# A change to a kernel

A Trainium2 kernel in Tile for eight cores. Each change is traced through the code before it is run; then its result is given, and at the end why.

## The inputs

From the reference program:

~~~python
D_MODEL = 1024
BATCH = 1
SEQ = 2048
DEPTH = 1
CHUNK = 64
QBLOCK = 128
EPS = 1e-6
D_MIX_A = D_MODEL
HGRN_EXPAND = 128
HGRN_HEADS = D_MIX_A // HGRN_EXPAND
HGRN_DK = HGRN_EXPAND
HGRN_DV = D_MIX_A // HGRN_HEADS
D_MIX_B = D_MODEL
SB_HEAD_DIM = 64
SB_HEADS = D_MIX_B // SB_HEAD_DIM
D_MIX = D_MIX_A + D_MIX_B
IN_WIDTHS = (HGRN_HEADS * HGRN_DK, HGRN_HEADS * HGRN_DK, D_MIX_A, D_MIX_A,
             D_MIX_B, D_MIX_B, D_MIX_B, D_MIX_B)
D_IN = sum(IN_WIDTHS)
IN_OFFSETS = tuple(int(v) for v in np.cumsum(IN_WIDTHS)[:-1])
kernel_name = "hybrid_hgrn2_stickbreaking_adaln_trunk"
_drawn_inputs = setup_float32
def setup_float32(seed: int = 0) -> dict:
    key = jax.random.key(0)
    ks = jax.random.split(key, 12)
    f32 = jnp.float32
    x = jax.random.normal(ks[0], (BATCH, SEQ, D_MODEL), f32)
    c = jax.random.normal(ks[1], (BATCH, D_MODEL), f32)
    w_ada = jax.random.normal(ks[2], (DEPTH, D_MODEL, 3 * D_MODEL), f32) * (0.5 * D_MODEL ** -0.5)
    b_ada = jax.random.normal(ks[3], (DEPTH, 3 * D_MODEL), f32) * 0.01
    norm_g = 1.0 + 0.01 * jax.random.normal(ks[4], (DEPTH, D_MODEL), f32)
    w_in = jax.random.normal(ks[5], (DEPTH, D_MODEL, D_IN), f32) * D_MODEL ** -0.5
    lb_logits = jax.random.normal(ks[6], (DEPTH, HGRN_HEADS * HGRN_DK), f32)
    hgrn_norm_g = 1.0 + 0.01 * jax.random.normal(ks[7], (DEPTH, HGRN_DV), f32)
    sb_norm_g = 1.0 + 0.01 * jax.random.normal(ks[8], (DEPTH, SB_HEAD_DIM), f32)
    w_out = jax.random.normal(ks[9], (DEPTH, D_MIX, D_MODEL), f32) * D_MIX ** -0.5
    final_g = 1.0 + 0.01 * jax.random.normal(ks[10], (D_MODEL,), f32)
    return {"x": x, "c": c, "w_ada": w_ada, "b_ada": b_ada, "norm_g": norm_g,
            "w_in": w_in, "lb_logits": lb_logits, "hgrn_norm_g": hgrn_norm_g,
            "sb_norm_g": sb_norm_g, "w_out": w_out, "final_g": final_g}
def setup_float32(seed=0):
    import zlib
    import numpy as np
    out = dict(_drawn_inputs(seed))
    spreads = {}
    factors = {'b_ada': 7.178, 'norm_g': 8.0, 'hgrn_norm_g': 8.0, 'sb_norm_g': 8.0, 'final_g': 5.845}
    for name, (base, spread) in spreads.items():
        noise = np.random.default_rng([zlib.crc32(name.encode()), seed]).standard_normal(out[name].shape)
        drawn = base * np.exp(spread * noise) if base else spread * noise
        out[name] = __import__('jax').numpy.asarray(drawn.astype(out[name].dtype))
    for name, factor in factors.items():
        out[name] = (out[name] * factor).astype(out[name].dtype)
    return out
def setup_inputs():
    return {k: jnp.asarray(v).astype(jnp.bfloat16) for k, v in setup_float32(0).items()}
~~~

## The kernel

This version passes the check below.

~~~python
import numpy as np
import ml_dtypes
from contextlib import ExitStack
import concourse.bass as bass
from concourse import mybir
F32 = mybir.dt.float32
BF = mybir.dt.bfloat16
FR = mybir.dt.float32r
U16 = mybir.dt.uint16
QDT = FR
A = mybir.ActivationFunctionType
O = mybir.AluOpType
EPS = 1e-6
D = 1024
S = 2048
GROUPS = [list(range(8))]
SLOT_BLOCK = [4, 5, 6, 2, 1, 0, 3, 7]
BQ, BK, BV, AI, AF, AQ, AG, BG = range(8)
ZMAX = 43.0
PRI = 40
LEVELS = [1, 2, 4, 8, 16, 32, 64]
def input_shard_spec():
    sh = ("core_a", "core_b", "hbm")
    return {"w_ada": (None, None, sh), "b_ada": (None, sh)}
def _constants():
    r = np.arange(128)
    ident = np.eye(128)
    tneg = -(r[:, None] >= r[None, :]).astype(np.float32)
    oneg = -np.ones((128, 128))
    mska = (r[None, :] >= r[:, None]).astype(np.float32)
    bneg = -30000.0 * np.eye(128)
    on128 = np.full((128, 128), 1.0 / 128)
    on64 = np.kron(np.eye(2), np.full((64, 64), 1.0 / 64))
    masks = [np.eye(128)]
    for h in LEVELS:
        n = r // (2 * h)
        right = (r // h) % 2
        m = (n[:, None] == n[None, :]) & (right[:, None] == 0) & (right[None, :] == 1)
        masks.append(m)
    pair = np.kron(np.ones((2, 2)), np.eye(64))
    return np.concatenate([ident, pair, tneg, oneg, mska, bneg, on128, on64] + masks, axis=1).astype(np.float32)
def kernel(tc, ins, outs):
    nc = tc.nc
    out = outs[0]
    x, w_in, w_out = ins["x"], ins["w_in"], ins["w_out"]
    pid = nc.sync.partition_id()
    consts_np = _constants().astype(ml_dtypes.bfloat16)
    nconst = consts_np.shape[1]
    cdram = nc.inline_tensor(np.ascontiguousarray(consts_np[:, 256:]), name="consts_tab")
    idram = nc.inline_tensor(np.ascontiguousarray(consts_np[:, :256]), name="ident_tab")
    with ExitStack() as es:
        cp = es.enter_context(tc.sbuf_pool(name="const", bufs=1))
        big = es.enter_context(tc.sbuf_pool(name="big", bufs=6))
        wk = es.enter_context(tc.sbuf_pool(name="work", bufs=2))
        sbp = es.enter_context(tc.sbuf_pool(name="sbp", bufs=4))
        pj = es.enter_context(tc.psum_pool(name="pj", bufs=2))
        pz = es.enter_context(tc.psum_pool(name="pz", bufs=5))
        po = es.enter_context(tc.psum_pool(name="po", bufs=1))
        nc.scalar.preload_act_table_set("natural_log_exp_and_others")
        craw = cp.tile([128, 8], BF, name="craw")
        nc.sync.dma_start(out=craw[:], in_=ins["c"][0, :].rearrange("(p k) -> p k", k=8))
        brow = cp.tile([1, 384], BF, name="brow")
        nc.scalar.dma_start(out=brow[:], in_=ins["b_ada"][0:1, :])
        wada = cp.tile([128, 8, 384], BF, name="wada", tag="fTw")
        nc.sync.dma_start(out=wada[:], in_=ins["w_ada"][0].rearrange("(p k) n -> p k n", k=8))
        xt = []
        for g in range(2):
            t = cp.tile([128, D], BF, name=f"xt{g}", tag=f"xt{g}")
            for u in range(2):
                nc.sync.dma_start(out=t[u * 64:(u + 1) * 64, :],
                                  in_=x[0, bass.ds(pid * 64 + (2 * g + u) * 512, 64), :])
            xt.append(t)
        cst = cp.tile([128, nconst], BF, name="cst")
        nc.scalar.dma_start(out=cst[:, 0:256], in_=idram[:, :])
        grow = cp.tile([16, 128], BF, name="grow")
        nc.scalar.dma_start(out=grow[0:8, :], in_=ins["norm_g"][0, :].rearrange("(k p) -> k p", p=128))
        nc.scalar.dma_start(out=grow[8:9, :], in_=ins["hgrn_norm_g"][0:1, :])
        nc.scalar.dma_start(out=grow[9:10, 0:64], in_=ins["sb_norm_g"][0:1, :])
        nc.scalar.dma_start(out=grow[9:10, 64:128], in_=ins["sb_norm_g"][0:1, :])
        nc.sync.dma_start(out=cst[:, 256:], in_=cdram[:, :])
        frow = cp.tile([1, D], BF, name="frow")
        nc.scalar.dma_start(out=frow[:], in_=ins["final_g"][:].unsqueeze(0))
        W = cp.tile([128, 8, 8, 128], BF, name="W")
        def load_w(s):
            nc.sync.dma_start(
                out=W[:, :, s, :],
                in_=w_in[0, :, bass.ds(pid * 128 + SLOT_BLOCK[s] * 1024, 128)].rearrange("(k p) n -> p k n", p=128),
            )
        def gate_w(s, src):
            nc.gpsimd.tensor_copy(out=W[0:1, 0, s, 0:1], in_=src)
            load_w(s)
        wo = {}
        def load_wo(a, rh, gate):
            t = big.tile([128, 4, D], BF, name=f"wo{a}{rh}", tag="big")
            if gate is not None:
                nc.gpsimd.tensor_copy(out=t[0:1, 0, 0:1], in_=gate)
            r0 = a * 1024 + rh * 512
            nc.sync.dma_start(out=t[:], in_=w_out[0, r0:r0 + 512, :].rearrange("(r p) n -> p r n", p=128))
            wo[a, rh] = t
        def C(i):
            return cst[:, i * 128:(i + 1) * 128]
        ident, pairc, tneg, oneg, mska, bneg, on128, on64 = [C(i) for i in range(8)]
        def bank(name="pjt"):
            return pj.tile([128, 512], F32, name=name, tag="pjt")
        epst = cp.tile([128, 1], F32, name="epst")
        nc.vector.memset(epst[:], EPS)
        one1 = cp.tile([1, 128], BF, name="one1")
        nc.vector.memset(one1[:], 1.0)
        def sigmoid_from_exp(sig, e):
            nc.scalar.activation(sig, e, A.Ln, bias=1.0)
            nc.scalar.activation(sig, sig, A.Exp, scale=-1.0)
        ee = cp.tile([128, 8], F32, name="ee")
        ec = cp.tile([128, 8], F32, name="ec")
        nc.vector.tensor_scalar(out=ee[:], in0=craw[:], scalar1=-ZMAX, scalar2=None, op0=O.max)
        nc.scalar.activation(ee[:], ee[:], A.Exp, scale=-1.0)
        sigmoid_from_exp(ec[:], ee[:])
        cact = cp.tile([128, 8], BF, name="cact")
        nc.vector.tensor_tensor(out=cact[:], in0=ec[:], in1=craw[:], op=O.mult)
        mp = bank("mp")
        for m in range(3):
            for k in range(8):
                nc.tensor.matmul(mp[:, m:m + 1], lhsT=wada[:, k, m * 128:(m + 1) * 128], rhs=cact[:, k:k + 1],
                                 start=(k == 0), stop=False)
            nc.tensor.matmul(mp[:, m:m + 1], lhsT=brow[0:1, m * 128:(m + 1) * 128], rhs=one1[0:1, 0:1],
                             start=False, stop=True)
        mine = cp.tile([128, 3], F32, name="mine")
        nc.vector.tensor_copy(mine[:], mp[:, 0:3])
        mod = cp.tile([128, 8, 3], F32, name="mod")
        modv = mod[:].rearrange("p r f -> p (r f)")
        hT = [big.tile([128, 8, 8, 64], BF, name=f"hT{t}", tag="big") for t in range(4)]
        XT = [[cp.tile([128, 2, 4, 64], BF, name=f"XT{g}{q}", tag=f"osend{2 * g + q}") for q in range(2)] for g in range(2)]
        identr = cp.tile([128, 128], FR, name="identr")
        nc.vector.tensor_copy(identr[:], ident)
        rcvs = [cp.tile([128, 8, 128], BF, name=f"rcv{t}") for t in range(3)]
        rcvs.append([cp.tile([128, 8, 64], BF, name=f"rcv3{a}") for a in range(2)])
        frs = [nc.dram_tensor(f"fr{t}", [1024, 512], BF) for t in range(2)]
        ces = ExitStack()
        cc = ces.enter_context(tc.collective(
            replica_groups=GROUPS, sems=14,
            shared_outs=[mod[:]] + [h[:] for h in hT] + [r[:] for r in rcvs[:3]]
            + [f[:, :] for f in frs]))
        sems = cc.sems
        cc.remote_dma_broadcast_einops(mod[:], mine[:], remote_sem=sems[0], repeat="R p f -> S p R f")
        cc.wait_inc(sems[0], 16, acquire=[mod[:]])
        for s_ in (BQ, BK):
            gate_w(s_, mine[0:1, 0:1])
        gps = bank("gps")
        nc.tensor.matmul(gps[:, 0:10], lhsT=grow[0:10, :], rhs=ident[0:10, 0:10], start=True, stop=True)
        gcol = cp.tile([128, 10], F32, name="gcol")
        nc.vector.tensor_copy(gcol[:], gps[:, 0:10])
        xns = []
        for g in range(2):
            junk = wk.tile([128, D], BF, name="junk", tag="junk", bufs=1)
            ss = wk.tile([128, 1], F32, name="ss")
            nc.scalar.activation(junk[:], xt[g][:], A.Square, accum_out=ss[:])
            nc.scalar.activation(ss[:], ss[:], A.Ln, bias=epst[:], scale=1.0 / D)
            nc.scalar.activation(ss[:], ss[:], A.Exp, scale=-0.5)
            xn = [sbp.tile([128, 512], FR, name="xn", tag=f"ac{g}{q}", bufs=1) for q in range(2)]
            for q in range(2):
                nc.vector.tensor_scalar(out=xn[q][:], in0=xt[g][:, q * 512:(q + 1) * 512], scalar1=ss[:],
                                        scalar2=None, op0=O.mult)
            xns.append(xn)
        s1 = cp.tile([128, 8], F32, name="s1")
        nc.vector.scalar_tensor_tensor(out=s1[:], in0=modv[:, 8:16], scalar=1.0, in1=gcol[:, 0:8],
                                       op0=O.add, op1=O.mult)
        for g in range(2):
            for q in range(2):
                tp = bank("tp")
                for kk in range(4):
                    nc.tensor.matmul(tp[:, kk * 128:(kk + 1) * 128], lhsT=xns[g][q][:, kk * 128:(kk + 1) * 128],
                                     rhs=identr[:], start=True, stop=True)
                for kk in range(4):
                    k = q * 4 + kk
                    dst = XT[g][q][:, :, kk, :]
                    src = tp[:, kk * 128:(kk + 1) * 128].rearrange("p (u t) -> p u t", u=2)
                    if q == 0:
                        nc.vector.tensor_scalar(out=dst, in0=src, scalar1=s1[:, k:k + 1], scalar2=modv[:, k:k + 1],
                                                op0=O.mult, op1=O.add)
                    else:
                        nc.scalar.activation(dst, src, A.Identity, bias=modv[:, k:k + 1], scale=s1[:, k:k + 1])
            for u in range(2):
                t = 2 * g + u
                for q in range(2):
                    cc.remote_dma_broadcast_einops(hT[t][:, :, 4 * q:4 * q + 4, :], XT[g][q][:, u, :, :],
                                                   remote_sem=sems[1 + 2 * t + q], repeat="R p k t -> S p R k t")
                for s_ in ((BV, AI), (BG, AF), (AQ, AG), ())[t]:
                    gate_w(s_, XT[g][1][0:1, u, 3, 63:64])
        for t in range(4):
            for q in range(2):
                cc.wait_inc(sems[1 + 2 * t + q], 16, acquire=[hT[t][:, :, 4 * q:4 * q + 4, :]])
        hg, sg = gcol[:, 8:9], gcol[:, 9:10]
        for g in range(2):
            xh = cp.tile([128, 2, 512], BF, name=f"xh{g}", tag=f"xt{g}")
            for u in range(2):
                for half in range(2):
                    nc.sync.dma_start(out=xh[half * 64:(half + 1) * 64, u, :],
                                      in_=x[0, bass.ds(pid * 64 + (2 * g + u) * 512, 64), half * 512:(half + 1) * 512])
            xt[g] = xh
        tnegr = cp.tile([128, 128], FR, name="tnegr")
        nc.vector.tensor_copy(tnegr[:], tneg)
        onegr = cp.tile([128, 128], FR, name="onegr")
        nc.vector.tensor_copy(onegr[:], oneg)
        pairf = cp.tile([128, 128], F32, name="pairf")
        nc.vector.tensor_copy(pairf[:], pairc)
        bqT = cp.tile([128, S], QDT, name="bqT")
        bkT = cp.tile([128, S], QDT, name="bkT")
        vi = cp.tile([128, 16, 256], BF, name="vi")
        fT = cp.tile([128, S], F32, name="fT", tag="fTw")
        kT = cp.tile([128, S], BF, name="kT")
        qT = cp.tile([128, S], BF, name="qT")
        gaT = cp.tile([128, S], BF, name="gaT")
        gbT = cp.tile([128, S], BF, name="gbT")
        def proj_T(slot, tg, evac, nrest=0):
            st = {}
            def part(k0):
                def f():
                    if k0 == 0:
                        st["ps"] = bank()
                    ps = st["ps"]
                    for k in range(k0, k0 + 4):
                        nc.tensor.matmul(ps[:].rearrange("p (r t) -> p r t", r=8), lhsT=W[:, k, slot, :],
                                         rhs=hT[tg][:, :, k, :], start=(k == 0), stop=(k == 7))
                    if k0 == 4:
                        st["rest"] = evac(ps)
                return f
            return [part(0), part(4)] + [lambda i=i: st["rest"][i]() for i in range(nrest)]
        def vi_unit(tg):
            st = {}
            def part(i):
                def f():
                    if i % 2 == 0:
                        st["ps"] = bank()
                    ps = st["ps"]
                    for k in range(8):
                        for u in range(2):
                            nc.tensor.matmul(ps[u * 64:(u + 1) * 64, (i % 2) * 256:(i % 2 + 1) * 256],
                                             lhsT=hT[tg][:, 2 * i + u, k, :],
                                             rhs=W[:, k, BV:AI + 1, :].rearrange("p a n -> p (a n)"),
                                             start=(k == 0), stop=(k == 7), skip_group_check=True)
                    if i % 2 == 1:
                        tb = tg * 4 + i - 1
                        nc.vector.tensor_copy(vi[:, tb:tb + 2, :], ps[:].rearrange("p (a n) -> p a n", a=2))
                return f
            return [part(i) for i in range(4)]
        def qkv(tg):
            sl = slice(tg * 512, (tg + 1) * 512)
            def evq(ps):
                nc.vector.tensor_scalar(out=bqT[:, sl], in0=ps[:], scalar1=0.125, scalar2=None, op0=O.mult)
            def evk(ps):
                nc.vector.tensor_copy(bkT[:, sl], ps[:])
            return proj_T(BQ, tg, evq) + proj_T(BK, tg, evk) + vi_unit(tg)
        def silu_proj(slot, tg, dst):
            sl = slice(tg * 512, (tg + 1) * 512)
            def ev(ps):
                xr = wk.tile([128, 512], BF, name="xr", bufs=2)
                nc.vector.tensor_scalar(out=xr[:], in0=ps[:], scalar1=-ZMAX, scalar2=None, op0=O.max)
                e = wk.tile([128, 512], BF, name="e_sig", bufs=2)
                def acts():
                    sig = wk.tile([128, 512], F32, name="sig", tag="f2k", bufs=3)
                    nc.scalar.activation(sig[:], xr[:], A.Exp, scale=-1.0)
                    nc.scalar.activation(sig[:], sig[:], A.Ln, bias=1.0)
                    nc.scalar.activation(e[:], sig[:], A.Exp, scale=-1.0)
                def mul():
                    nc.vector.tensor_tensor(out=dst[:, sl], in0=xr[:], in1=e[:], op=O.mult)
                return [acts, mul]
            return proj_T(slot, tg, ev, 2)
        def f_proj(tg):
            sl = slice(tg * 512, (tg + 1) * 512)
            def ev(ps):
                e = wk.tile([128, 512], F32, name="e_f", tag="f2k", bufs=3)
                nc.vector.tensor_scalar(out=e[:], in0=ps[:], scalar1=-ZMAX, scalar2=None, op0=O.max)
                def acts():
                    nc.scalar.activation(e[:], e[:], A.Exp, scale=-1.0)
                    sigmoid_from_exp(fT[:, sl], e[:])
                def mul():
                    nc.gpsimd.tensor_tensor(out=kT[:, sl], in0=fT[:, sl], in1=e[:], op=O.mult)
                return [acts, mul]
            return proj_T(AF, tg, ev, 2)
        def pipe(*units):
            n = max(2 * i + len(u) for i, u in enumerate(units))
            ticks = [[] for _ in range(n)]
            for i, u in enumerate(units):
                for k, f in enumerate(u):
                    ticks[2 * i + k].append(f)
            return [lambda fs=fs: [f() for f in fs] for fs in ticks]
        def bg(tg):
            return silu_proj(BG, tg, gbT)
        def aq(tg):
            return silu_proj(AQ, tg, qT)
        def ag(tg):
            return silu_proj(AG, tg, gaT)
        def gate_norm(ps, ones, gvec, gateT, tg, a, ftag):
            st = {}
            def square():
                sq = wk.tile([128, 512], BF, name="sq", tag="b1k" + ftag, bufs=1)
                nc.scalar.activation(sq[:], st["ob"][:], A.Square)
                st["sq"] = sq
            def mean():
                rs = bank("rs")
                nc.tensor.matmul(rs[:], lhsT=ones, rhs=st["sq"][:], start=True, stop=True)
                rstd = wk.tile([128, 512], F32, name="rstd", tag=ftag, bufs=2)
                nc.scalar.activation(rstd[:], rs[:], A.Ln, bias=epst[:])
                nc.scalar.activation(rstd[:], rstd[:], A.Exp, scale=-0.5)
                st["rstd"] = rstd
            def scale():
                on = wk.tile([128, 512], BF, name="on", tag="b1k" + ftag, bufs=1)
                nc.vector.scalar_tensor_tensor(out=on[:], in0=st["ob"][:], scalar=gvec, in1=st["rstd"][:], op0=O.mult,
                                               op1=O.mult)
                nc.vector.tensor_tensor(out=get_osend(tg, a)[:, :, 0:64] if tg == 3 else get_osend(tg, a)[:, :, a * 64:(a + 1) * 64],
                                        in0=on[:].rearrange("p (s t) -> p s t", s=8),
                                        in1=gateT[:, tg * 512:(tg + 1) * 512].rearrange("p (s t) -> p s t", s=8),
                                        op=O.mult)
            def copy():
                ob = wk.tile([128, 512], F32, name="ob", tag=ftag, bufs=2)
                nc.scalar.activation(ob[:], ps[:], A.Copy)
                st["ob"] = ob
            return [copy, square, mean, scale]
        osends = {}
        def get_osend(tg, a):
            key = (tg, a) if tg == 3 else tg
            if key not in osends:
                if tg == 3:
                    osends[key] = cp.tile([128, 8, 64], BF, name=f"os3{a}", tag=["osend3", "xnx"][a])
                else:
                    osends[key] = cp.tile([128, 8, 128], BF, name=f"os{tg}", tag=f"osend{tg}")
            return osends[key]
        class Pair:
            pass
        pairs = []
        for tg in range(4):
            for step in range(4 * tg + 4):
                p = Pair()
                p.tg, p.step, p.j = tg, step, 4 * tg + 3 - step
                p.off = max(0, p.j - 4 * tg) * 128
                p.diag = p.j >= 4 * tg
                pairs.append(p)
        att = {}
        def hp(h):
            return slice(h * 64, (h + 1) * 64)
        def st_qk(p):
            with tc.high_priority(offset=PRI):
                st_qk_(p)
        def st_qk_(p):
            if p.step == 0:
                a = [[sbp.tile([128, 512], FR, name=f"acc{h}{i}", tag=f"ac{h}{i}", bufs=1) for i in range(2)]
                     for h in range(2)]
                for h in range(2):
                    for i in range(2):
                        nc.gpsimd.memset(a[h][i][:].bitcast(F32), 0.0)
                att[p.tg] = a
            p.z = [pz.tile([128, 512], F32, name="z") for h in range(2)]
            for h in range(2):
                nc.tensor.matmul(p.z[h][:, p.off:], lhsT=bkT[hp(h), p.j * 128:(p.j + 1) * 128],
                                 rhs=bqT[hp(h), p.tg * 512 + p.off:(p.tg + 1) * 512], start=True, stop=True)
            if p.diag:
                for h in range(2):
                    nc.tensor.matmul(p.z[h][:, p.off:p.off + 128], lhsT=mska, rhs=bneg, start=False, stop=True,
                                     skip_group_check=True)
            for h in range(2):
                nc.vector.tensor_scalar(out=p.z[h][:, p.off:], in0=p.z[h][:, p.off:], scalar1=ZMAX, scalar2=None,
                                        op0=O.min)
        def st_sp(p, h):
            with tc.high_priority(offset=PRI):
                st_sp_(p, h)
        def st_sp_(p, h):
            if h == 0:
                p.sp = [None, None]
            sp = sbp.tile([128, 512], FR, name="sp")
            nc.scalar.activation(sp[:, p.off:], p.z[h][:, p.off:], A.Exp)
            nc.scalar.activation(sp[:, p.off:], sp[:, p.off:].bitcast(F32), A.Ln, bias=1.0)
            p.sp[h] = sp
        def st_acc(p, h):
            if p.j > 0:
                a0, a1 = att[p.tg][h][p.step % 2], att[p.tg][h][(p.step + 1) % 2]
                nc.gpsimd.tensor_tensor(out=a1[:, p.off:], in0=a0[:, p.off:].bitcast(F32),
                                        in1=p.sp[h][:, p.off:].bitcast(F32), op=O.add)
        def st_cum(p):
            with tc.high_priority(offset=PRI):
                st_cum_(p)
        def st_cum_(p):
            for h in range(2):
                nc.tensor.matmul(p.z[h][:, p.off:], lhsT=tnegr[:], rhs=p.sp[h][:, p.off:], start=False, stop=True,
                                 skip_group_check=True)
            coff = p.off + 128 if p.diag else 0
            if coff < 512:
                for h in range(2):
                    nc.tensor.matmul(p.z[h][:, coff:], lhsT=onegr[:], rhs=att[p.tg][h][p.step % 2][:, coff:],
                                     start=False, stop=True, skip_group_check=True)
        def st_w(p, h):
            with tc.high_priority(offset=PRI):
                st_w_(p, h)
        def st_w_(p, h):
            if h == 0:
                p.w = [None, None]
            w = sbp.tile([128, 512], BF, name="w")
            nc.scalar.activation(w[:, p.off:], p.z[h][:, p.off:], A.Exp)
            p.w[h] = w
        oTs = {}
        urgent = []
        def st_pv(p):
            with tc.high_priority(offset=PRI):
                st_pv_(p)
        def st_pv_(p):
            if p.step == 0:
                oTs[p.tg] = po.tile([128, 512], F32, name="oT")
            oT = oTs[p.tg]
            for h in range(2):
                nc.tensor.matmul(oT[hp(h), p.off:], lhsT=vi[:, p.j, h * 64:(h + 1) * 64], rhs=p.w[h][:, p.off:],
                                 start=(p.step == 0), stop=(p.j == 0), skip_group_check=True)
            if p.j == 0:
                urgent.extend(gate_norm(oT, on64, sg, gbT, p.tg, 1, "f2s"))
        Sf = cp.tile([128, 5, 128], F32, name="Sf")
        Sb = cp.tile([128, 16, 128], BF, name="Sb")
        def hgrn(tg):
            gs = slice(tg * 512, (tg + 1) * 512)
            pre = fT[:, gs]
            q, k = qT[:, gs], kT[:, gs]
            s = {}
            def score_mm(lhs, rhs):
                ps = bank("sc")
                for c in range(4):
                    cs = slice(c * 128, (c + 1) * 128)
                    nc.tensor.matmul(ps[:, cs], lhsT=lhs[:, cs], rhs=rhs[:, cs], start=True, stop=True)
                return ps
            def score_ev(lvl, ps):
                msk = C(8 + lvl)
                dst = s["A"][:].rearrange("p (c n) -> p c n", c=4)
                src = ps[:].rearrange("p (c n) -> p c n", c=4)
                if lvl == 0:
                    nc.vector.tensor_tensor(out=dst, in0=src, in1=msk.unsqueeze(1).to_broadcast([128, 4, 128]),
                                            op=O.mult)
                else:
                    nc.vector.copy_predicated(
                        out=dst, mask=msk.bitcast(U16).unsqueeze(1).to_broadcast([128, 4, 128]), data=src)
            def level(li):
                def f():
                    h = LEVELS[li]
                    def v(t):
                        return t.rearrange("p (n two h) -> p n two h", two=2, h=h)
                    if li == 0:
                        s["A"] = wk.tile([128, 512], BF, name="A", tag="hA", bufs=2)
                        s["suf"] = wk.tile([128, 512], F32, name="suf", tag="suf", bufs=1)
                        if tg == 0:
                            nc.gpsimd.memset(Sf[:, 4, :], 0.0)
                            nc.gpsimd.memset(Sb[:, 0, :], 0.0)
                        nc.gpsimd.memset(s["suf"][:], 1.0)
                        ps = score_mm(k, q)
                    else:
                        ps = score_mm(s["qk"][:], s["qk"][:])
                    suf = s["suf"]
                    tr = wk.tile([128, 256], F32, name="tr", bufs=1)
                    qk = wk.tile([128, 512], BF, name="qk")
                    s["qk"] = qk
                    nn = 512 // (2 * h)
                    tot_r = tr[:, 0:nn].unsqueeze(2).to_broadcast([128, nn, h])
                    tot_l = v(pre)[:, :, 0, h - 1:h].to_broadcast([128, nn, h])
                    nc.vector.tensor_copy(tr[:, 0:nn].unsqueeze(2), v(pre)[:, :, 1, h - 1:h])
                    if h == 1:
                        nc.gpsimd.tensor_copy(out=v(qk[:])[:, :, 0, :], in_=v(k)[:, :, 0, :])
                        nc.gpsimd.tensor_copy(out=v(suf[:])[:, :, 0, :], in_=tot_r)
                    else:
                        nc.vector.tensor_tensor(out=v(qk[:])[:, :, 0, :], in0=v(k)[:, :, 0, :],
                                                in1=v(suf[:])[:, :, 0, :], op=O.mult)
                        nc.gpsimd.tensor_tensor(out=v(suf[:])[:, :, 0, :], in0=v(suf[:])[:, :, 0, :], in1=tot_r,
                                                op=O.mult)
                    nc.vector.tensor_tensor(out=v(qk[:])[:, :, 1, :], in0=v(q)[:, :, 1, :], in1=v(pre)[:, :, 1, :],
                                            op=O.mult)
                    score_ev(li, ps)
                    nc.vector.tensor_tensor(out=v(pre)[:, :, 1, :], in0=v(pre)[:, :, 1, :], in1=tot_l, op=O.mult)
                return f
            def last():
                ps = score_mm(s["qk"][:], s["qk"][:])
                s["qd"] = wk.tile([128, 512], BF, name="qd", bufs=1)
                kd = wk.tile([128, 512], BF, name="kd", bufs=1)
                s["kd"] = kd
                nc.vector.tensor_tensor(out=kd[:], in0=k, in1=s["suf"][:], op=O.mult)
                nc.vector.tensor_tensor(out=s["qd"][:], in0=q, in1=pre, op=O.mult)
                score_ev(7, ps)
            def keys():
                kps = pj.tile([128, 1024], BF, name="kps", tag="pjt")
                for c in range(4):
                    nc.tensor.transpose(kps[:, c * 128:(c + 1) * 128], s["kd"][:, c * 128:(c + 1) * 128], ident)
                kds = wk.tile([128, 4, 128], BF, name="kds", bufs=1)
                s["kds"] = kds
                nc.vector.tensor_copy(kds[:].rearrange("p c n -> p (c n)"), kps[:, 0:512])
            def states():
                ds = bank("ds")
                for c in range(4):
                    nc.tensor.matmul(ds[:, c * 128:(c + 1) * 128], lhsT=s["kds"][:, c, :],
                                     rhs=vi[:, tg * 4 + c, 128:256], start=True, stop=True)
                for c in range(4):
                    ci = tg * 4 + c
                    if ci == 15:
                        break
                    nc.vector.scalar_tensor_tensor(out=Sf[:, c + 1, :], in0=Sf[:, c or 4, :],
                                                   scalar=pre[:, c * 128 + 127:c * 128 + 128],
                                                   in1=ds[:, c * 128:(c + 1) * 128], op0=O.mult, op1=O.add)
                nb = 3 if tg == 3 else 4
                nc.gpsimd.tensor_copy(out=Sb[:, tg * 4 + 1:tg * 4 + 1 + nb, :], in_=Sf[:, 1:1 + nb, :])
            def outs_():
                ops = bank("ops")
                for c in range(4):
                    ci = tg * 4 + c
                    cs = slice(c * 128, (c + 1) * 128)
                    nc.tensor.matmul(ops[:, cs], lhsT=vi[:, ci, 128:256], rhs=s["A"][:, cs], start=True, stop=False)
                    nc.tensor.matmul(ops[:, cs], lhsT=Sb[:, ci, :], rhs=s["qd"][:, cs], start=False, stop=True)
                s["gn"] = gate_norm(ops, on128, hg, gaT, tg, 0, "f2h")
                s["gn"][0]()
            return [level(i) for i in range(7)] + [last, keys, states, outs_] + [lambda i=i: s["gn"][i]() for i in range(1, 4)]
        gate_b = cp.tile([128, 512], F32, name="gate_b")
        fin_b = cp.tile([128, 512], BF, name="fin_b")
        def prep_out():
            ps = bank("gb")
            for half in range(2):
                for q in range(4):
                    kk = half * 4 + q
                    gl = wk.tile([128, 64], F32, name="gl")
                    nc.gpsimd.tensor_copy(out=gl[:], in_=modv[:, 16 + kk:17 + kk].to_broadcast([128, 64]))
                    nc.tensor.matmul(ps[half * 64:(half + 1) * 64, q * 128:(q + 1) * 128], lhsT=gl[:],
                                     rhs=identr[:].bitcast(F32), start=True, stop=True)
            nc.vector.tensor_copy(gate_b[:], ps[:])
            ps = bank("fb")
            for half in range(2):
                nc.tensor.matmul(ps[half * 64:(half + 1) * 64, :], lhsT=one1[0:1, 0:64],
                                 rhs=frow[0:1, half * 512:(half + 1) * 512], start=True, stop=True)
            nc.vector.tensor_copy(fin_b[:], ps[:])
        def outproj(tg):
            s = {}
            def send():
                while urgent:
                    urgent.pop(0)()
                cc.remote_dma_broadcast_einops(rcvs[tg][:], get_osend(tg, 0)[:], remote_sem=sems[9 + tg],
                                               rearrange="R p S x -> S p R x")
                cc.wait_inc(sems[9 + tg], 16, acquire=[rcvs[tg][:]], expected_ns=2500)
            def send_half(a):
                def f():
                    rcv = rcvs[3][a]
                    c2 = late["cc"]
                    c2.remote_dma_broadcast_einops(rcv[:], get_osend(3, a)[:], remote_sem=c2.sems[a],
                                                   rearrange="R p S x -> S p R x")
                    c2.wait_inc(c2.sems[a], 16, acquire=[rcv[:]], expected_ns=2000)
                return f
            def mm(i0, n=4):
                def f():
                    if i0 == 0:
                        s["ps"] = bank("y")
                    for i in range(i0, i0 + n):
                        if tg < 3:
                            R, a = i // 2, i % 2
                            lhs = rcvs[tg][:, R, a * 64:(a + 1) * 64]
                        else:
                            R, a = i % 8, i // 8
                            lhs = rcvs[3][a][:, R, :]
                        for half in range(2):
                            nc.tensor.matmul(s["ps"][half * 64:(half + 1) * 64, :], lhsT=lhs,
                                             rhs=wo[a, R // 4][:, R % 4, half * 512:(half + 1) * 512], start=(i == 0),
                                             stop=(i == 15), skip_group_check=True)
                return f
            def fin():
                r = wk.tile([128, 512], F32, name="r", bufs=1)
                nc.vector.tensor_tensor(out=r[:], in0=s["ps"][:], in1=gate_b[:], op=O.mult)
                nc.vector.tensor_tensor(out=r[:], in0=r[:], in1=xt[tg // 2][:, tg % 2, :], op=O.add)
                s["r"] = r
            def fin2():
                junk = wk.tile([128, 512], BF, name="junk2", tag="junk", bufs=1)
                ss = wk.tile([128, 1], F32, name="ss")
                nc.scalar.activation(junk[:], s["r"][:], A.Square, accum_out=ss[:])
                s["ss"] = ss
            def fin3():
                sp = bank("ssp")
                ss = s["ss"]
                nc.tensor.matmul(sp[:, 0:1], lhsT=pairf[:], rhs=ss[:], start=True, stop=True)
                rs = wk.tile([128, 1], F32, name="rs1")
                nc.scalar.activation(rs[:], sp[:, 0:1], A.Ln, bias=epst[:], scale=1.0 / D)
                nc.scalar.activation(rs[:], rs[:], A.Exp, scale=-0.5)
                s["rs"] = rs
            def fin4():
                rs = s["rs"]
                fo = cp.tile([128, 512], BF, name=f"fo{tg}", tag=f"fo{tg % 2}")
                nc.vector.scalar_tensor_tensor(out=fo[:], in0=s["r"][:], scalar=rs[:], in1=fin_b[:], op0=O.mult, op1=O.mult)
                s["fo"] = fo
            def gather():
                fr = frs[tg]
                cc.remote_dma_broadcast_einops(fr[:, :], s["fo"][:], remote_sem=sems[12 + tg],
                                               repeat="R p n -> S (R p) n")
                cc.wait_inc(sems[12 + tg], 16, acquire=[fr[:, :]])
                frv = fr[:, :].rearrange("(r h t) n -> h r t n", h=2, t=64)
                ov = out[0, tg * 512:(tg + 1) * 512, :].rearrange("(r t) n -> r t n", t=64)
                for half in range(2):
                    nc.sync.dma_start(out=ov[:, :, half * 512:(half + 1) * 512], in_=frv[half])
            def late_gather():
                c2 = late["cc"]
                dst = late["fin"][tg - 2]
                c2.remote_dma_broadcast_einops(dst[:], s["fo"][:], remote_sem=c2.sems[tg], repeat="R p n -> S p R n")
                c2.wait_inc(c2.sems[tg], 16, acquire=[dst[:]], expected_ns=2000)
                ov = out[0, tg * 512:(tg + 1) * 512, :].rearrange("(r t) n -> t r n", t=64)
                for half in range(2):
                    eng = nc.sync if half == 0 else nc.scalar
                    eng.dma_start(out=ov[:, :, half * 512:(half + 1) * 512],
                                  in_=dst[half * 64:(half + 1) * 64, :, :])
            if tg == 3:
                return [send_half(0)], [send_half(1), mm(0, 8), mm(8, 8), fin, fin2, fin3, fin4, late_gather]
            return [send], [mm(i) for i in (0, 4, 8, 12)] + [fin, fin2, fin3, fin4], [gather if tg < 2 else late_gather]
        late = {}
        def open_late():
            ces.close()
            late["fin"] = [big.tile([128, 8, 512], BF, name=f"fin{t}", tag="big") for t in (2, 3)]
            late["cc"] = ces.enter_context(tc.collective(
                replica_groups=GROUPS, sems=4,
                shared_outs=[t[:] for t in late["fin"]] + [r[:] for r in rcvs[3]]))
        def nop():
            pass
        def merge(a, b):
            res = []
            ia = ib = 0
            while ia < len(a) or ib < len(b):
                if ib >= len(b) or (ia < len(a) and ia * len(b) <= ib * len(a)):
                    res.append(a[ia])
                    ia += 1
                else:
                    res.append(b[ib])
                    ib += 1
            return res
        def wo_loads(items):
            def f():
                for a, rh, gate in items:
                    load_wo(a, rh, gate)
            return [f]
        for f in qkv(0):
            f()
        gate3 = hT[3][0:1, 0, 0, 0:1]
        h0, h1, h2, h3 = [hgrn(t) for t in range(4)]
        (sd0, op0, g0), (sd1, op1, g1), (sd2, op2, g2), (op3a, op3b) = [outproj(t) for t in range(4)]
        fill = [
            pipe(bg(0)) + qkv(1),
            wo_loads([(0, 0, gate3), (1, 0, gate3)]) + pipe(f_proj(0), aq(0), ag(0)) + merge(pipe(bg(1)) + qkv(2), h0)
            + [prep_out],
            pipe(f_proj(1), aq(1), ag(1)) + sd0 + wo_loads([(0, 1, None), (1, 1, None)])
            + merge(pipe(bg(2)) + qkv(3) + op0 + pipe(f_proj(2), aq(2)), h1),
            merge(pipe(f_proj(3), ag(2), aq(3)) + sd1 + [nop, nop] + g0 + pipe(bg(3), ag(3)) + op1, h2) + sd2
            + merge([nop] + g1 + [open_late, nop] + op2, h3) + g2 + op3a,
        ]
        n = len(pairs)
        cnt = [4, 8, 12, 16]
        pos = [0, 0, 0, 0]
        def pump(tg, k):
            if urgent:
                urgent.pop(0)()
            tgt = -(-len(fill[tg]) * k // (2 * cnt[tg] - 2))
            while pos[tg] < min(tgt, len(fill[tg])):
                fill[tg][pos[tg]]()
                pos[tg] += 1
        st_qk(pairs[0])
        st_qk(pairs[1])
        for h in range(2):
            st_sp(pairs[0], h)
            st_acc(pairs[0], h)
        for i, p in enumerate(pairs):
            nx = pairs[i + 1] if i + 1 < n else None
            st_cum(p)
            if nx:
                st_sp(nx, 0)
            st_w(p, 0)
            pump(p.tg, 2 * p.step + 2 if p.step >= cnt[p.tg] - 2 else 2 * p.step + 1)
            if i + 2 < n:
                st_qk(pairs[i + 2])
            if nx:
                st_acc(nx, 0)
                st_sp(nx, 1)
                st_acc(nx, 1)
            st_w(p, 1)
            pump(p.tg, 2 * p.step + 2)
            if i > 0:
                st_pv(pairs[i - 1])
        st_pv(pairs[-1])
        while urgent:
            urgent.pop(0)()
        for f in op3b:
            f()
        ces.close()
~~~

## The check

Each version is built for the chip and then run in the instruction-level simulator with its race detector on. The run must end, and the outputs must be finite and agree with the reference within bounds. A version can fail by a data race, a semaphore race, a deadlock, NaN or inf, wrong values, a read of memory that it has not written, or a refusal by the build. The simulator fills memory that was never written with NaN and refuses most reads of bytes that still belong to an earlier tile. Tile gives a tile its slot at its first write; tiles of one tag take their slots in the order in which the code first writes them, while other ready work may be reordered; a deadlock over slots is found when the kernel is built. The race detector takes semaphore waits and drains, with what follows from them, as order. Queue order serves between TensorE's matmuls and transposes, except in the row-tile case below; on another engine it does not order a compute instruction's write after an earlier compute instruction's read, whatever the distance. It also counts as data races, when nothing orders them, two engines on one PSUM bank and 32-partition quadrant, reads included; two matmuls from different row tiles of one tiling mode into one bank and quadrant; and two Pool instructions in which different Q7 cores both read or both write the same 16 partitions, the cores being counted from each operand's start partition. A wait on an engine's compute instruction covers its earlier compute instructions. Most reads of SBUF or PSUM bytes last written under another tensor's name are refused, padding included.

## Change 1, to the kernel above

~~~diff
--- before.py
+++ after.py
@@ -17,7 +17,7 @@
 SLOT_BLOCK = [4, 5, 6, 2, 1, 0, 3, 7]
 BQ, BK, BV, AI, AF, AQ, AG, BG = range(8)
 ZMAX = 43.0
-PRI = 40
+PRI = 100
 LEVELS = [1, 2, 4, 8, 16, 32, 64]
 def input_shard_spec():
     sh = ("core_a", "core_b", "hbm")
@@ -496,7 +496,7 @@
                                                    scalar=pre[:, c * 128 + 127:c * 128 + 128],
                                                    in1=ds[:, c * 128:(c + 1) * 128], op0=O.mult, op1=O.add)
                 nb = 3 if tg == 3 else 4
-                nc.gpsimd.tensor_copy(out=Sb[:, tg * 4 + 1:tg * 4 + 1 + nb, :], in_=Sf[:, 1:1 + nb, :])
+                nc.vector.tensor_copy(Sb[:, tg * 4 + 1:tg * 4 + 1 + nb, :], Sf[:, 1:1 + nb, :])
             def outs_():
                 ops = bank("ops")
                 for c in range(4):
@@ -633,12 +633,12 @@
         (sd0, op0, g0), (sd1, op1, g1), (sd2, op2, g2), (op3a, op3b) = [outproj(t) for t in range(4)]
         fill = [
             pipe(bg(0)) + qkv(1),
-            wo_loads([(0, 0, gate3), (1, 0, gate3)]) + pipe(f_proj(0), aq(0), ag(0)) + merge(pipe(bg(1)) + qkv(2), h0)
-            + [prep_out],
-            pipe(f_proj(1), aq(1), ag(1)) + sd0 + wo_loads([(0, 1, None), (1, 1, None)])
-            + merge(pipe(bg(2)) + qkv(3) + op0 + pipe(f_proj(2), aq(2)), h1),
-            merge(pipe(f_proj(3), ag(2), aq(3)) + sd1 + [nop, nop] + g0 + pipe(bg(3), ag(3)) + op1, h2) + sd2
-            + merge([nop] + g1 + [open_late, nop] + op2, h3) + g2 + op3a,
+            wo_loads([(0, 0, gate3), (1, 0, gate3)]) + pipe(f_proj(0), aq(0), ag(0))
+            + merge(pipe(bg(1)) + qkv(2) + pipe(f_proj(1), aq(1)), h0) + [prep_out],
+            [nop] * 4 + merge(pipe(ag(1), bg(2)) + sd0 + qkv(3) + pipe(f_proj(2), aq(2), ag(2)), h1)
+            + wo_loads([(0, 1, None), (1, 1, None)])
+            + merge(pipe(f_proj(3), aq(3)) + op0, h2),
+            [nop] * 2 + sd1 + sd2 + merge(pipe(bg(3), ag(3)) + g0 + op1, h3) + g1 + [open_late] + op3a + op2 + g2,
         ]
         n = len(pairs)
         cnt = [4, 8, 12, 16]
@@ -646,7 +646,9 @@
         def pump(tg, k):
             if urgent:
                 urgent.pop(0)()
-            tgt = -(-len(fill[tg]) * k // (2 * cnt[tg] - 2))
+            if k <= 2 and tg > 0:
+                return
+            tgt = -(-len(fill[tg]) * k * 3 // (2 * (2 * cnt[tg] - 2)))
             while pos[tg] < min(tgt, len(fill[tg])):
                 fill[tg][pos[tg]]()
                 pos[tg] += 1
~~~

### Trace

1. The hunks, in order.
 - `PRI = 40` becomes `PRI = 100`: the offset of every `tc.high_priority` block (`st_qk`, `st_sp`, `st_cum`, `st_w`, `st_pv`).
 - `states()`: the copy of `Sf[:, 1:1+nb, :]` (fp32) into `Sb` (bf16) moves from Pool to VectorE.
 - `fill`: units move between the four lists. Tags `pjt`, `big`, `fo0/1`, `f2k`, `f2s`, `f2h`, `osend*`, and the sends and gathers on `sems[9..13]` and the late semaphores, are touched in order only.
 - `pump`: returns for `k <= 2` when `tg > 0`; otherwise the target grows by 3/2.

2. Completeness of `fill`. bg, aq, ag and f_proj each appear for 0 to 3: bg(0) in list 0; f_proj(0), aq(0), ag(0), bg(1), f_proj(1), aq(1) in list 1; ag(1), bg(2), f_proj(2), aq(2), ag(2), f_proj(3), aq(3) in list 2; bg(3), ag(3) in list 3. qkv(1..3), h0..h3, sd0..sd2, op0..op2, g0..g2, `prep_out`, `open_late` and `op3a` appear once each, and `op3b` still runs at the end. Nothing is lost or doubled.

3. Does `pump` still finish qkv before `st_qk` reads it? For tg 0, pair 4 is issued by `st_qk` at i=2, after a pump with k = 2*2+2 = 6; the list has 4+8 = 12 units and the target is ceil(12*6*3/12) = 18, so all run. For tg 1, i=10 is step 6, k=14, denominator 28: 1.5 times the length, all run. For tg 2, i=22 is step 10, k=22: all run. The early return hits only step 0, and step 0 of tg 1..3 needs nothing from its own list. `min(tgt, len(fill[tg]))` bounds the overshoot. Closed.

4. HGRN inputs. h0 follows f_proj(0), aq(0), ag(0). h1 starts in list 2; f_proj(1) and aq(1) ended in list 1, and ag(1) is in the first units of the merge, while `gn[3]`, its only reader, is h1's last unit. h2 follows the whole first merge of list 2, which holds f_proj(2), aq(2), ag(2). h3 follows f_proj(3), aq(3). `pipe(bg(3), ag(3))` has 6 units out of 15 against h3's 14, so ag(3)'s `mul` precedes h3's last `scale`. vi blocks for tg come from qkv(tg), one list earlier or, for h3, in list 2. The four chains run strictly one after another, so the carry `Sf[:, 4, :]` keeps its order, and `suf`, `tr`, `kd`, `qd`, `kds` (one buffer) never have two live owners.

5. The send of tg 0. In list 2 the lengths are 4 nops, merge(23, 14) = 37, 1, merge(14, 14) = 28: 70. At k=3 the target is ceil(70*9/44) = 15: the nops and 11 merge units. The merge goes a0 b0 a1 b1 a2 a3 b2 a4 b3 a5 a6, and a6 is `sd0`. h0's gate was written in list 1. The attention gate of tg 0 entered `urgent` at i=4 and was popped in the pumps of tg 1, and bg(0) precedes it. Does the `while urgent` in `send` run tg 1's gate too early? It entered at i=12; bg(1) is in list 1, so `gbT` is written. Closed.

6. Sends 1 and 2. List 3 has 2+1+1+29+1+1+1+8+1 = 45 units; at k=3 the target is ceil(45*9/60) = 7, so both sends run at i=25. The gate of tg 2 is queued by `st_pv(pairs[23])` at the end of i=24; the first pump of i=25 pops `copy`, and `sd1` pops square, mean, scale. `osend2` is thus whole before `sd2`; its h2 half ended in list 2, its gate bg(2) too. Had these units run at k=1 or 2, `urgent` would still be empty and `sd2` would have sent half-written bytes; `if k <= 2 and tg > 0: return` prevents that.

7. `pjt` has two banks; can three tiles be open at once? HGRN units open and drain their bank within one unit (`outs_` drains through `gn[0]()`). A projection holds one over two units; `pipe` starts the next unit two ticks later, after the evacuation. `vi_unit` holds one for two parts. An outproj holds one from `mm(0)` to `fin`. Projections and outprojs lie in sequence in the same list, for example `pipe(f_proj(3), aq(3)) + op0`, so at most one is held plus one transient (HGRN, `mean` of urgent). Two suffice. In list 3, `op2` stands alone with urgent at most.

8. `big` has six slots: hT0..3, wo00, wo10. wo01 and wo11 need two of them back. hT0's last reader is ag(0) in list 1, hT1's is ag(1), early in list 2, and the loads come after that merge. `op0` reads wo[a, 1] after the loads, in program order. The `fin` tiles need two more: hT2's last reader is ag(2) in list 2, hT3's is ag(3) in list 3's merge, before `open_late`. Closed.

9. The other tags. `fo2` (tag fo0) is written in `op2`, after g0; `fo3` (fo1) after g1. In `pipe`, tick 3 runs the first unit's `mul` before the next unit's evacuation, so `xr`, `e_sig` and `f2k` have room. `r` and `junk` serve one outproj at a time. The acc memsets of the next tg still stand before the last `st_cum` of the old one; they need its release, but that `st_cum` needs only adds issued earlier, so no cycle arises.

10. Collectives. Every use of the first `cc` in `fill` (sd0..2, g0, g1) precedes `open_late`. After it come `send_half(0)` on late sems[0], `op2`, and `late_gather` on sems[2]; `op3b` uses sems[1] and sems[3]. Each semaphore has one send and one wait of 16. `osend3` is complete for a=0 because h3 has ended. `rcvs[2]` is still read after the first collective closes, but nothing writes it again. How close orders the cores is in code not printed; its position after all uses of `cc` is what can be checked.

11. The `Sb` copy on VectorE. The operands are SBUF, 128 partitions, one input, a cast copy: legal. `Sf` is written and then read on the same engine. The Trainium skill's Vector page warns that the DRAIN does not make a same-engine read-after-write safe, so a wait is needed. Does one arise? All are accesses of tracked tiles, and dependencies are generated with their semaphores, as for `pre`, which VectorE writes at each level and reads at the next. The following chain's `Sf[:, 1]` write after this read is tracked likewise. The Pool memset of `Sb[:, 0]` is a different range. Pool loses an instruction; no manual wait named it.

12. PRI. A larger offset reorders only ready work. Data edges and the per-tag order of first writes stay. z tiles: at `st_qk(i+2)` live ones are pair i+1's two and pair i's h1, plus two new: five, the bank count. `sp` and `w` (four) are released by `st_cum`, `st_acc` and `st_pv`, none of which waits on a later tile of its own tag. Bank reuse passes through a reader on another engine, so the row-tile matmuls of the two heads stay ordered; in one pair they go to separate banks.

13. Weighing. No fault was followed to a failure. The riskiest new access is `sd2` immediately after `sd1` at k=3, reading `osend2`; it is closed by the `k <= 2` return together with `while urgent:` in `send`. The remaining doubt is scheduler order around the collective waits under the new priority, which the printed lines do not show. The forecast is a pass.

Verdict before the run: it passes the check (chance of passing: 82 in 100).

### Result

The version passed the check.

## Why change 1 passed

A near version read memory that it had not written, or went out of bounds:

~~~text
concourse.bass_interp.WorkerFailure: Worker process crashed during simulation: 8 (exit code 1)
Worker 8 raised RuntimeError: Attempt to read data for sbuf tensor os2_1971 (id: 285) accessed memory that's potentially conflicting with
- XT10_190 (line 131, id: 28)
~~~

From that version to this one:

~~~diff
--- before.py
+++ after.py
@@ -647,4 +647,6 @@
             if urgent:
                 urgent.pop(0)()
+            if k <= 2 and tg > 0:
+                return
             tgt = -(-len(fill[tg]) * k * 3 // (2 * (2 * cnt[tg] - 2)))
             while pos[tg] < min(tgt, len(fill[tg])):
~~~

The change makes `pump` run fill units 3/2 faster and moves `sd1 + sd2` to the head of the last list, behind `[nop] * 2`. `sd2` broadcasts all of `os2`, but the attention half of that tile (`a * 64:(a + 1) * 64` with a = 1) is written by `gate_norm`. Its units enter `urgent` only when `st_pv(pairs[23])` runs, at the end of i=24.

The last list has 45 units. Without the added lines, k=1 at i=24 gives ceil(45·3/60) = 3, which runs `sd1`, and k=2 gives ceil(45·6/60) = 5, which runs `sd2`. `while urgent:` in `send` then finds an empty list, so the send reads the a = 1 columns unwritten. `os2` has tag `osend2`, the slot that `XT10` held under `tag=f"osend{2 * g + q}"`. The near version's message names exactly `os2_1971` and `XT10_190`.

`if k <= 2 and tg > 0: return` postpones both sends to k=3 at i=25: one pump pops `copy`, `sd1` pops the other three, and `sd2` follows with `os2` whole. The rule comes from the check's text: most reads of bytes last written under another tensor's name are refused. In the kernel before the change, `sd2` stood behind the whole merge with h2.

On a chip. No chip run of this version is shown, and a pass in the simulator leaves that open.

The trace in hindsight. The forecast was right, by the right cause. Step 6 decided it: it recounts to 45 units, target 7 at k=3, and says what k=2 would have sent; the near run confirms this.

Step 4, "one list earlier or, for h3, in list 2", is false: h0's `qkv(0)` runs before all lists and h1's `qkv(1)` is in list 0, two lists earlier. Both are still early enough.

Step 9, "needs only adds issued earlier", is false: the last `st_cum` also reads `p.sp[1]`, from `st_sp(nx, 1)`, issued after that `st_qk`. It does not wait for the memsets' tiles, so no cycle follows.

Steps 10 and 12 rested partly on unprinted collective and scheduler code; the pass settles them for the simulator only.

To carry over. When a change speeds up a static work pump or moves a send to the front of its list, recount the first trips: each unit that reads a tile must run after the step that queues the last writer of the bytes it reads, and a "drain the queue" loop helps only once that writer has been queued.
